# A change to a kernel

A Trainium2 kernel in raw Bass. Each change is traced through the code before it is run; then its result is given, and at the end why.

## The inputs

From the reference program:

~~~python
D_MODEL = 1024
BATCH = 1
SEQ = 1024
DEPTH = 2
GRID_W = 64
CTX_LEN = 256
HEAD_DIM = 64
GROUP_HEADS = 4
GROUP_WIDTH = GROUP_HEADS * HEAD_DIM
N_MIXERS = 4
MIX_WIDTH = N_MIXERS * GROUP_WIDTH
KV_HEADS = 2
KV_GROUPS = GROUP_HEADS // KV_HEADS
KV_WIDTH = KV_HEADS * HEAD_DIM
GDN_CONV = 3
GDN_CHUNK = 64
HGRN_CHUNK = 16
Q_BLOCK = 128
WINDOW = 128
ROPE_THETA = 10000.0
D_FF = 2816
FFN_CONV = 3
N_MOD = 6
EPS = 1e-6
NEG = -1e30
F32 = jnp.float32
IN_SIZES = (
    3 * GROUP_WIDTH,
    GROUP_WIDTH,
    2 * GROUP_HEADS,
    2 * GROUP_HEADS,
    GROUP_WIDTH,
    2 * KV_WIDTH,
    GROUP_WIDTH,
    2 * KV_WIDTH,
    GROUP_WIDTH,
    2 * GROUP_WIDTH,
    GROUP_WIDTH,
    GROUP_WIDTH,
)
IN_WIDTH = sum(IN_SIZES)
kernel_name = 'hybrid_parallel_heads_dit_block'
_drawn_inputs = setup_inputs
def setup_inputs(seed: int = 0) -> dict:
    key = jax.random.key(seed)
    ks = jax.random.split(key, 25)
    def normal(k, shape, scale):
        return jax.random.normal(k, shape, F32) * scale
    def gain(k, shape):
        return 1.0 + 0.05 * jax.random.normal(k, shape, F32)
    dt = jnp.exp(jax.random.uniform(ks[14], (DEPTH, 2, GROUP_HEADS), F32, math.log(1e-3), math.log(1e-1)))
    return {
        'x': normal(ks[0], (BATCH, SEQ, D_MODEL), 1.0),
        'c': normal(ks[1], (BATCH, D_MODEL), 1.0),
        'ctx': normal(ks[2], (BATCH, CTX_LEN, D_MODEL), 1.0),
        'c_ctx': normal(ks[3], (D_MODEL,), 1.0),
        'ada_w': normal(ks[4], (DEPTH, D_MODEL, N_MOD * D_MODEL), D_MODEL ** -0.5),
        'ada_b': normal(ks[5], (DEPTH, N_MOD * D_MODEL), 0.02),
        'norm_pre_mix': gain(ks[6], (DEPTH, D_MODEL)),
        'norm_post_mix': gain(ks[7], (DEPTH, D_MODEL)),
        'norm_pre_ffn': gain(ks[8], (DEPTH, D_MODEL)),
        'norm_post_ffn': gain(ks[9], (DEPTH, D_MODEL)),
        'w_in': normal(ks[10], (DEPTH, D_MODEL, IN_WIDTH), D_MODEL ** -0.5),
        'w_out': normal(ks[11], (DEPTH, MIX_WIDTH, D_MODEL), MIX_WIDTH ** -0.5),
        'gdn_conv_w': normal(ks[12], (DEPTH, GDN_CONV, 3 * GROUP_WIDTH), GDN_CONV ** -0.5),
        'gdn_a_log': jnp.log(jax.random.uniform(ks[13], (DEPTH, 2, GROUP_HEADS), F32, 1.0, 16.0)),
        'gdn_dt_bias': dt + jnp.log(-jnp.expm1(-dt)),
        'gdn_norm': gain(ks[15], (DEPTH, HEAD_DIM)),
        'attn_q_norm': gain(ks[16], (DEPTH, HEAD_DIM)),
        'attn_k_norm': gain(ks[17], (DEPTH, HEAD_DIM)),
        'swa_sink': normal(ks[18], (DEPTH, GROUP_HEADS), 0.5),
        'hgrn_lb_raw': normal(ks[19], (DEPTH, 2, GROUP_WIDTH), 0.5),
        'hgrn_norm': gain(ks[20], (DEPTH, HEAD_DIM)),
        'ffn_w_up': normal(ks[21], (DEPTH, D_MODEL, 2 * D_FF), D_MODEL ** -0.5),
        'ffn_conv_w': normal(ks[22], (DEPTH, FFN_CONV, 2 * D_FF), FFN_CONV ** -0.5),
        'ffn_conv_b': normal(ks[23], (DEPTH, 2 * D_FF), 0.02),
        'ffn_w_down': normal(ks[24], (DEPTH, D_FF, D_MODEL), D_FF ** -0.5),
    }
def setup_inputs(seed=0):
    import zlib
    import numpy as np
    out = dict(_drawn_inputs(seed))
    spreads = {}
    factors = {'gdn_norm': 2.953,
     'attn_q_norm': 8.0,
     'attn_k_norm': 8.0,
     'swa_sink': 59.076,
     'hgrn_lb_raw': 7.213,
     'hgrn_norm': 2.904,
     'ffn_conv_b': 4.096}
    for name, (base, spread) in spreads.items():
        noise = np.random.default_rng([zlib.crc32(name.encode()), seed]).standard_normal(out[name].shape)
        drawn = base * np.exp(spread * noise) if base else spread * noise
        out[name] = jnp.asarray(drawn.astype(out[name].dtype))
    for name, factor in factors.items():
        out[name] = (out[name] * factor).astype(out[name].dtype)
    return out
~~~

## The kernel

This version passes the check below. Parts that the changes do not touch are left out, as marked.

~~~python
from contextlib import ExitStack
import numpy as np
import concourse.bass as bass
from concourse import mybir
ALU = mybir.AluOpType
ACT = mybir.ActivationFunctionType
F32 = mybir.dt.float32
F32R = mybir.dt.float32r
U32 = mybir.dt.uint32
BF16 = mybir.dt.bfloat16
AX_X = mybir.AxisListType.X
P = 128
D_MODEL = 1024
SEQ = 1024
CTX = 256
T = SEQ + CTX
DEPTH = 2
HD = 64
# ... lines 19 to 22 left out
KF = D_FF // P
# ... lines 24 to 28 left out
T_HF, T_HI, T_BK, T_BV, T_CK, T_CV, T_GK, T_GV, T_GQ, T_Z, T_BQ, T_CQ, T_HQ, T_HG, T_BETA = (
# ... lines 30 to 32 left out
N_IN = 27
# ... lines 34 to 38 left out
V_GCONV = V_POST_FFN + KD
V_FCONV = V_GCONV + 18
V_FBIAS = V_FCONV + 3 * 2 * KF
V_GNORM = V_FBIAS + 2 * KF
V_QNORM = V_GNORM + 1
V_KNORM = V_QNORM + 1
V_HNORM = V_KNORM + 1
# ... lines 46 to 48 left out
V_SINK = V_LB + DEPTH * 4
# ... lines 50 to 53 left out
N_BLOCKS = ITEM_START[1] + N_IN * ITEM[1]
# ... lines 55 to 104 left out
class Chip:
    def __init__(self, nc):
        self.nc = nc
        self.count = 0
# ... lines 109 to 114 left out
    def sb(self, stack, name, shape, dt=F32, side=None):
        return stack.enter_context(self.nc.sbuf_tensor(f"{name}_{self.count}", shape, dt, side=side))
# ... lines 117 to 120 left out
    def banks(self, stack, name, n):
        return stack.enter_context(self.nc.psum_tensor(f"{name}_{self.count}", [P, n * 512], F32))
    def sem(self, stack, name):
        return stack.enter_context(self.nc.semaphore(f"{name}_{self.count}"))
    def sems(self, stack, name, n):
        return [self.sem(stack, f"{name}{i}") for i in range(n)]
    def mark(self, name):
        if name not in self.lent:
            if len(self.lent) == len(self.marks):
                self.marks.append(Mark(self.sem(self.whole, f"mark{len(self.marks)}")))
            self.lent[name] = self.marks[len(self.lent)]
        return self.lent[name]
# ... lines 133 to 136 left out
    def vec(self, col, n=1):
        return self.vecs[:, col:col + n]
# ... lines 139 to 144 left out
        self.sem, self.base = sem, 0
    def at(self, n):
        return self.base + n
def load_phase(k, a):
    with k.phase() as st:
        own_a, vecs_dve, diff_act, own_v = (k.sem(st, s) for s in ("own_a", "vecs_dve", "diff_act", "own_v"))
        vecs_in, x_in = k.sem(st, "vecs_in"), k.sem(st, "x_in")
        with k.nc.Block() as block:
# ... lines 153 to 163 left out
            def _(act):
# ... lines 165 to 167 left out
                for l in range(DEPTH):
                    act.activation(k.all_sink[:, l], k.all_vecs[:, l, V_SINK:V_SINK + H], ACT.Copy,
                                   scale=-float(HD ** 0.5))
# ... lines 171 to 220 left out
def row_factor(k, act, own, out, sums, width):
    act.activation(out, sums, ACT.Ln, scale=1.0 / width, bias=k.eps[:, 0:1]).then_inc(own, 1)
    act.wait_ge(own, 1)
    act.sem_inc(own, -1)
    act.activation(out, out, ACT.Exp, scale=-0.5).then_inc(own, 1)
    act.wait_ge(own, 1)
    act.sem_inc(own, -1)
class Norm:
    def __init__(self, k, st, n, m_shift, m_scale, sq, acc, r, ps, spill=None, ada=None):
        self.k, self.n, self.m_shift, self.m_scale = k, n, m_shift, m_scale
        self.sq, self.acc, self.r, self.ps, self.spill, self.ada = sq, acc, r, ps, spill, ada
        self.sq_full, self.sq_free = k.sems(st, "sq_full", 2), k.sems(st, "sq_free", 2)
        self.acc_pe, self.sum_act, self.root_dve = (k.sem(st, s) for s in ("acc_pe", "sum_act", "root_dve"))
        self.scaled, self.hi_dve, self.hi_pool = (k.sem(st, s) for s in ("scaled", "round_dve", "round_pool"))
        self.even_pe, self.odd_pe, self.spilled = k.sem(st, "even_pe"), k.sem(st, "odd_pe"), k.sem(st, "spilled")
        self.own_a, self.own_v, self.own_p = (k.sem(st, s) for s in ("norm_act", "norm_dve", "norm_pool"))
        self.ada_in = [k.mark(f"ada_in{i}") for i in range(KD)]
        self.cond_done, self.ada_done, self.rows_done, self.turned = (
            k.mark(s) for s in ("ada_cond", "ada_done", "ada_rows", "ada_turned"))
    def load_ada(self, eng, first):
        for i in range(first, KD, 2):
            eng.dma_start(self.ada_place(i), self.ada[:, i]).then_inc(self.ada_in[i].sem, 16)
    def close(self):
        if self.ada is not None:
            for m in self.ada_in + self.k.x_tiles:
                m.base += 16
            for m in (self.cond_done, self.ada_done, self.rows_done, self.turned):
                m.base += 1
    def sync(self, sp):
        if self.ada is not None:
            self.load_ada(sp, 0)
        if self.spill is not None:
            sp.dma_start(self.spill, self.k.xT[:, :, :]).then_inc(self.spilled, 16)
    def scalar(self, act, between):
        k, n, r = self.k, self.n, self.r
# ... lines 256 to 261 stand in the diff
            if t >= 2:
                act.wait_ge(self.sq_free[t % 2], 1)
                act.sem_inc(self.sq_free[t % 2], -1)
            act.activation(self.sq[:, t % 2, 0:n], k.xT[:, t, 0:n], ACT.Square).then_inc(self.sq_full[t % 2], 1)
        between()
        act.wait_ge(self.sum_act, 1)
        act.sem_inc(self.sum_act, -1)
        row_factor(k, act, self.own_a, r[:, 0:n], self.ps[:, 0:n], D_MODEL)
        act.sem_inc(self.root_dve, 1)
        if self.ada is not None:
            act.wait_ge(self.ada_done.sem, self.ada_done.at(1))
            for i, place in enumerate(self.ada_sums):
                ins = act.activation(self.ada_rows[:, i, :], place, ACT.Copy)
            ins.then_inc(self.rows_done.sem, 1)
# ... lines 276 to 293 left out
    def vector(self, dve, between):
# ... lines 295 to 324 left out
        dve.wait_ge(self.root_dve, 1)
# ... lines 326 to 376 left out
def split_products(pe, ps, w, rhs, n_k, n, ready=None):
# ... lines 378 to 387 left out
def input_projection_phase(k, a, layer):
    with k.phase() as st:
        w_hi = k.sb(st, "w_hi", [P, 2, KD, P], F32R)
        raw, w_lo = k.twin(st, "w_raw", [P, 2, KD, P])
        out = k.sb(st, "rows", [P, 2, T])
        sq, acc = k.sb(st, "sq", [P, 2, T]), k.sb(st, "acc", [P, T])
        ps = [k.banks(st, f"ps{s}", 3) for s in range(2)]
        w_in, w_free, hi_dve, w_pe = (k.sems(st, s, 2) for s in ("w_in", "w_free", "hi_dve", "w_pe"))
        ps_full, ps_free = k.sems(st, "ps_full", 2), k.sems(st, "ps_free", 2)
        out_free = k.sems(st, "out_free", 2)
        own_a, own_v, mix_in = k.sem(st, "own_a"), k.sem(st, "own_v"), k.sem(st, "mix_in")
        pairs = N_IN // 2
        first_tile = N_IN - 1
        n_own = SEQ if layer == DEPTH - 1 else T
        whole_pairs = T_GQ // 2
# ... lines 403 to 405 left out
        ada_in, ada_free = k.sems(st, "item_in", 2), k.sems(st, "item_free", 2)
# ... lines 407 to 416 left out
        def load(sp, s, tile):
            sp.wait_ge(w_free[s], 1)
            sp.sem_inc(w_free[s], -1)
            sp.dma_start(raw[:, s], a["w_in"][layer, tile]).then_inc(w_in[s], 16)
# ... lines 421 to 424 left out
        def round_weights(act, s):
            act.wait_ge(w_in[s], 16)
            act.sem_inc(w_in[s], -16)
            act.activation(w_hi[:, s], raw[:, s], ACT.Copy).then_inc(own_a, 1)
# ... lines 429 to 431 left out
        def rest_of_weights(dve, s):
            dve.wait_ge(hi_dve[s], 1)
            dve.sem_inc(hi_dve[s], -1)
            dve.tensor_tensor(w_lo[:, s], raw[:, s], w_hi[:, s].bitcast(F32), ALU.subtract).then_inc(own_v, 1)
# ... lines 436 to 443 left out
        def multiply(pe, s, n, ready=None):
            pe.wait_ge(w_pe[s], 1)
            pe.sem_inc(w_pe[s], -1)
# ... lines 447 to 453 stand in the diff
            if next_item is not None:
# ... lines 455 to 461 stand in the diff
            act.dma_start(k.rows[tile][:, 0:n], out[:, s, 0:n]).then_inc(out_free[s], 16)
            if more:
                round_weights(act, s)
        with k.nc.Block() as block:
            @block.sync
            def _(sp):
                norm.sync(sp)
                load(sp, 0, N_IN - 1)
# ... lines 470 to 473 left out
                with sp.Fori(0, pairs - 1) as i:
# ... lines 475 to 515 left out
            def _(act):
# ... lines 517 to 523 left out
                act.activation(k.cact[:, :, :], k.cact[:, :, :], ACT.Silu).then_inc(own_a, 1)
# ... lines 525 to 527 left out
                load_item(act, 0, first_tile)
                collect(act, 0, first_tile, T, next_item=0)
# ... lines 530 to 540 stand in the diff
                    act.wait_ge(ps_free[s], 1)
                    act.sem_inc(ps_free[s], -1)
# ... lines 543 to 545 left out
def residual_phase(k, y, x, n, m_gate, reload=None):
    with k.phase() as st:
        sq = k.sb(st, "sq", [P, 2, T])
        acc = k.sb(st, "acc", [P, T])
        r = k.sb(st, "r", [P, T])
        ps = k.banks(st, "ps", 3)
        sq_full, sq_free = k.sems(st, "sq_full", 2), k.sems(st, "sq_free", 2)
        acc_pe, sum_act, root_dve = (k.sem(st, s) for s in ("acc_pe", "sum_act", "root_dve"))
        own_a, own_v, x_in, scaled = (k.sem(st, s) for s in ("own_a", "own_v", "x_in", "scaled"))
        own_p, x_dve = k.sem(st, "own_p"), k.sem(st, "x_dve")
# ... lines 556 to 561 stand in the diff
                        act.sem_inc(sq_free[t % 2], -1)
                    act.activation(sq[:, t % 2, 0:n], y[:, t, 0:n], ACT.Square).then_inc(sq_full[t % 2], 1)
                act.wait_ge(sum_act, 1)
                act.sem_inc(sum_act, -1)
                row_factor(k, act, own_a, r[:, 0:n], ps[:, 0:n], D_MODEL)
                act.sem_inc(root_dve, 1)
            @block.vector
            def _(dve):
                for t in range(KD):
                    dve.wait_ge(sq_full[t % 2], 1)
                    dve.sem_inc(sq_full[t % 2], -1)
                    if t == 0:
                        ins = dve.tensor_copy(acc[:, 0:n], sq[:, 0, 0:n])
                    else:
                        ins = dve.tensor_tensor(acc[:, 0:n], acc[:, 0:n], sq[:, t % 2, 0:n], ALU.add)
# ... lines 577 to 590 left out
                dve.wait_ge(root_dve, 1)
                dve.sem_inc(root_dve, -1)
# ... lines 593 to 642 left out
def rows_phase(k, jobs, trig=None):
    with k.phase() as st:
        raw = k.sb(st, "raw", [P, 2, T])
        sq = k.sb(st, "sq", [P, 2, T])
        r = k.sb(st, "r", [P, 2, T])
        rot = k.sb(st, "rot", [P, SEQ]) if trig is not None else None
        ps = [k.banks(st, f"ps{s}", 3) for s in range(2)]
        ps_rot = k.banks(st, "ps_rot", 2)
        raw_in, raw_free = k.sems(st, "raw_in", 2), k.sems(st, "raw_free", 2)
        centre_dve, taps_act, y_dve, sq_pe, sum_act, root_dve = (
# ... lines 653 to 656 left out
        own_a, own_v = k.sem(st, "own_a"), k.sem(st, "own_v")
# ... lines 658 to 663 left out
        def scalar_front(act, s, job):
            act.wait_ge(raw_in[s], 16)
            act.sem_inc(raw_in[s], -16)
            if job.taps is not None:
                act.activation(job.dest, raw[:, s, :], ACT.Copy,
                               scale=k.vec(V_GCONV + 6 + job.taps)).then_inc(own_a, 1)
# ... lines 670 to 689 left out
        def scalar_back(act, s, job):
            if job.width is not None:
# ... lines 692 to 695 left out
                act.activation(r[:, s, :], ps[s][:, 0:T], ACT.Sqrt, scale=1.0 / job.width,
                               bias=k.eps[:, 0:1]).then_inc(own_a, 1)
# ... lines 698 to 756 left out
        def tensor_front(pe, s, job):
            if job.width is not None:
                pe.wait_ge(sq_pe, 1)
                pe.sem_inc(sq_pe, -1)
                for lo, w in SEGS:
                    mm = pe.matmul(ps[s][:, lo:lo + w], k.const(C_BLK), sq[:, s, lo:lo + w], start=True, stop=True)
                mm.then_inc(sum_act, 1)
# ... lines 764 to 784 left out
        with k.nc.Block() as block:
            @block.sync
            def _(sp):
                for j, job in enumerate(jobs):
# ... lines 789 to 791 left out
                    sp.dma_start(raw[:, j % 2, :], k.rows[job.tile]).then_inc(raw_in[j % 2], 16)
# ... lines 793 to 805 left out
                    dve.sem_inc(r_free[s], -1)
# ... lines 807 to 874 stand in the diff
        soft = k.sb(st, "soft", [HD, T])
        came, a_dve, v_act, own_a, own_v = (k.sem(st, s) for s in ("came", "a_dve", "v_act", "own_a", "own_v"))
        g = slice(G_ROW, G_ROW + 2 * H)
        with k.nc.Block() as block:
            @block.sync
            def _(sp):
# ... lines 881 to 886 stand in the diff
                act.wait_ge(own_a, 1)
                act.sem_inc(own_a, -1)
                act.sem_inc(a_dve, 1)
# ... lines 890 to 895 stand in the diff
                act.wait_ge(own_a, 1)
                act.sem_inc(own_a, -1)
                act.activation(soft[g, :], soft[g, :], ACT.Ln, bias=1.0).then_inc(own_a, 1)
# ... lines 899 to 925 left out
def gdn_rows_phase(k, qkv):
    with k.phase() as st:
        raw = k.sb(st, "raw", [P, 3, T])
        sq = k.sb(st, "sq", [P, 2, T])
        ps = [k.banks(st, f"ps{s}", 3) for s in range(2)]
        factors = k.sb(st, "factors", [P, 4, T])
        r = [factors[:, j, :] for j in range(4)]
        raw_in = [k.mark(f"conv_in{s}") for s in range(3)]
        centre_done, tap_done, side_done, silu_done, sq_done, sums_done, ln_done, root_done, unit_done = (
# ... lines 935 to 937 left out
        with k.nc.Block() as block:
            @block.sync
            def _(sp):
                for j in range(6):
                    if j >= 3:
                        sp.wait_ge(side_done.sem, side_done.at(2 * (j - 2)))
                    sp.dma_start(raw[:, j % 3, :], k.rows[T_GDN[j]]).then_inc(raw_in[j % 3].sem, 16)
            @block.scalar
            def _(act):
                def centre(j):
                    act.wait_ge(raw_in[j % 3].sem, raw_in[j % 3].at(16 * (j // 3 + 1)))
                    act.activation(qkv[:, j, :], raw[:, j % 3, :], ACT.Copy, scale=k.vec(V_GCONV + 6 + j))\
                        .then_inc(centre_done.sem, 1)
                def silu(j):
                    act.wait_ge(side_done.sem, side_done.at(2 * j + 2))
                    act.activation(qkv[:, j, :], qkv[:, j, :], ACT.Silu).then_inc(silu_done.sem, 1)
# ... lines 954 to 1008 left out
def gdn_mixer_phase(k, qkv, bg_rows, out, with_ctx):
    with k.phase() as st:
# ... lines 1011 to 1031 left out
        after = k.sb(st, "after", [P, 2, NT, H])
# ... lines 1033 to 1066 left out
        w_done, w_copied, masks_done = mk("w_done"), mk("w_copied"), mk("masks_done")
# ... lines 1068 to 1108 left out
        with k.nc.Block() as block:
# ... lines 1110 to 1414 left out
            def _(act):
# ... lines 1416 to 1478 left out
                def key_solve(i):
# ... lines 1480 to 1484 left out
                    act.activation(wtn[:, :, :, :].rearrange("q d a t -> q (d a t)"), DT[:, :], ACT.Copy,
                                   scale=-1.0).then_inc(w_copied.sem, 1)
# ... lines 1487 to 1512 left out
            def _(dve):
                def prologue():
# ... lines 1515 to 1523 left out
                    for n in range(1, batches, 2):
# ... lines 1525 to 1527 left out
                        shape = "q c h f -> q (c h f)" if n < 5 else "q c r a f -> q (c r a f)"
# ... lines 1529 to 1746 left out
        for ms, n in ((g_done, 1), (kk_done, 1), (nm_done, 1), (attn_done, 1), (nbd_done, 1), (m0_done, 1), (t0_done, 1),
# ... lines 1748 to 1750 left out
            for m in ms:
                m.base += n * steps
        for m in o_begun + o_done:
            m.base += outs_before(steps)
        for m in state_done:
            m.base += 2 * steps + 1
def gdn_group(k, with_ctx):
    with k.phase() as st:
        qkv = k.sb(st, "qkv", [P, 6, T])
        bg_rows = k.sb(st, "bg", [P, T])
# ... lines 1761 to 1767 stand in the diff
        chunks = 2 * NT
        row = chunks * P + HD
        raw = k.sb(st, "raw", [P, 2, T])
        kk = k.sb(st, "kk", [P, 2, 2, T])
# ... lines 1772 to 1779 left out
        states = [t.rearrange("q d (j m) -> q d j m", m=HD) for t in (raw[:, :, :], q)]
        pairs = [k.banks(st, f"pair{s}", 2) for s in range(3)]
# ... lines 1782 to 1784 left out
        blocks = NT if with_ctx else SEQ // P
        n = blocks * P
# ... lines 1787 to 1794 stand in the diff
            k.mark(m) for m in ("dve_merged act_merged turn_done turn_taken add_done tots_done chunk_part gathered out_done "
                             "out_added").split())
        state_done = [k.mark(f"state_done{d}") for d in both]
        def keys_of(a, d):
            return kk[:, a, d, :].rearrange("q (c m) -> q c m", m=HD)
# ... lines 1800 to 1848 left out
        def wait_products(eng, a, l, g):
            eng.wait_ge(lv_done.sem, lv_done.at(lv_order.index((a, l, g)) + 1))
# ... lines 1851 to 1878 stand in the diff
                        w = 4 if g < 2 else 2
                        act.wait_ge(turn_done.sem, turn_done.at(m + 1))
                        act.activation(place[:, 4 * g:4 * g + w, :],
                                       turned[m % 2][:, 0:w * P].rearrange("q (c m) -> q c m", m=P), ACT.Copy)\
                            .then_inc(turn_taken.sem, 1)
                def gather(a, l):
                    for g in both:
# ... lines 1886 to 1888 left out
                        else:
                            act.wait_ge(rows_done.sem, rows_done.at(2 * a + 2))
# ... lines 1891 to 1893 left out
                        for d in both:
                            ins = act.activation(side(into[:, first:first + 10], l, d),
                                                 side(keys_of(a, d)[:, first:first + 10], l, d), ACT.Copy)
                        ins.then_inc(gathered.sem, 1)
                def widest(a):
                    for g, (c0, w) in enumerate(groups):
# ... lines 1900 to 1903 left out
                        for r in both:
                            for x in both:
                                keys = slice(HD * r + 32 * x, HD * r + 32 * x + 32)
# ... lines 1907 to 1922 stand in the diff
                widest(0)
# ... lines 1924 to 1933 left out
            def _(dve):
                def rows(a):
# ... lines 1936 to 1949 stand in the diff
                    ins.then_inc(started.sem, 1)
                    dve.tensor_tensor(o[:, a, 0:n], kk[:, a, 0, 0:n], kk[:, a, 1, 0:n], ALU.add).then_inc(diag_in.sem, 1)
                    dve.wait_ge(diag_in.sem, diag_in.at(2 * a + 1))
                    dve.tensor_tensor(o[:, a, 0:n], o[:, a, 0:n], q[:, a, 0:n], ALU.mult).then_inc(diag_in.sem, 1)
# ... lines 1954 to 1960 stand in the diff
                    first, last = 10 * g, min(10 * g + 10, 2 * blocks)
# ... lines 1962 to 2007 left out
                dve.memset(attn[:, :, :, :, :], 0.0).then_inc(clear_done.sem, 1)
# ... lines 2009 to 2011 left out
                ins.then_inc(masks_done.sem, 1)
                rows(0)
                start(0)
                diagonal(0)
                dve.wait_ge(clear_done.sem, clear_done.at(1))
                dve.wait_ge(masks_done.sem, masks_done.at(1))
                merge(0, 0)
                merge(0, 1)
                merge(0, 2)
# ... lines 2021 to 2027 stand in the diff
                for l in (3, 4):
# ... lines 2029 to 2033 left out
                dve.wait_ge(zero_done.sem, zero_done.at(1))
# ... lines 2035 to 2047 left out
            def _(pool):
                def scale(a, l, g):
# ... lines 2050 to 2063 left out
                for a in range(2):
                    pool.wait_ge(rows_done.sem, rows_done.at(2 * a + 2))
# ... lines 2066 to 2074 left out
            def _(pe):
# ... lines 2076 to 2103 left out
                def turns(first, src):
                    for g in range(3):
                        m = first + g
                        if m >= 2:
                            pe.wait_ge(turn_taken.sem, turn_taken.at(m - 1))
                        for c in range(4 * g, min(4 * g + 4, NT)):
# ... lines 2110 to 2116 stand in the diff
                    turns(6 + 6 * a + 3 * d, lambda c: kk[:, a, d, c * P:(c + 1) * P])
                def additions(a, d, g):
# ... lines 2119 to 2179 left out
                    for d in both:
                        additions(1, d, g)
# ... lines 2182 to 2189 stand in the diff
            m.base += count
        for m in state_done:
            m.base += 38
def hgrn_group(k, with_ctx):
# ... lines 2194 to 2200 stand in the diff
        ps = [k.banks(st, f"ps{s}", 3) for s in range(2)]
        ps_rot = k.banks(st, "ps_rot", 2)
        raw = [k.oT[:, i, :] for i in (0, 1, 4, 5)]
        squares = k.sb(st, "squares", [P, 2, T])
        sq = [squares[:, i, :] for i in range(2)]
        r = [k.oT[:, 2, :], k.oT[:, 3, :], squares[:, 1, :]]
        raw_in = [k.mark(f"raw_in{j}") for j in range(4)]
        sq_done, sums_done, ln_done, root_done, y_done = (
            k.mark(n) for n in ("sq_done", "sums_done", "ln_done", "root_done", "y_done"))
        rot_done, rot_taken, cos_done, roped, vt_done, vo_done = (
            k.mark(n) for n in ("rot_done", "rot_taken", "cos_done", "roped", "vt_done", "vo_done"))
        hi_done, lo_dve, lo_pool, dup_in, zero_done = (
            k.mark(n) for n in ("hi_done", "lo_dve", "lo_pool", "dup_in", "zero_done"))
        cos, sin = table[:, 3 * P:3 * P + SEQ], table[:, 3 * P + SEQ:]
# ... lines 2215 to 2217 left out
        with k.nc.Block() as block:
            @block.sync
            def _(sp):
                for j in range(4):
                    sp.dma_start(raw[j], k.rows[tiles[j]]).then_inc(raw_in[j].sem, 16)
# ... lines 2223 to 2232 left out
            def _(act):
                def square(j):
                    act.wait_ge(raw_in[j].sem, raw_in[j].at(16))
                    if j == 2:
                        act.wait_ge(sums_done.sem, sums_done.at(1))
                    act.activation(sq[j % 2], raw[j], ACT.Square).then_inc(sq_done.sem, 1)
                def factor(j):
                    act.wait_ge(sums_done.sem, sums_done.at(min(j + 2, 3) if j == 2 else j + 1))
                    act.activation(r[j], ps[j % 2][:, 0:T], ACT.Ln, scale=1.0 / HD, bias=k.eps[:, 0:1])\
                        .then_inc(ln_done.sem, 1)
                    act.wait_ge(ln_done.sem, ln_done.at(j + 1))
                    act.activation(r[j], r[j], ACT.Exp, scale=-0.5).then_inc(root_done.sem, 1)
# ... lines 2245 to 2253 left out
                for g in range(2):
                    act.activation(VO[:, g, :, 0:HD],
                                   ps[1][:, 0:T].rearrange("p (c f) -> p c f", f=P)[:, :, HD * g:HD * (g + 1)],
                                   ACT.Copy).then_inc(vo_done.sem, 1)
                act.wait_ge(roped.sem, roped.at(1))
                for g in range(2):
                    act.activation(KA[own_rows[g], g, :], raw[0][own_rows[g], :], ACT.Copy).then_inc(hi_done.sem, 1)
# ... lines 2261 to 2391 left out
def attention_phase(k, QA, QB, KA, KB, VO, oT_tile, window, table, with_ctx):
    with k.phase() as st:
# ... lines 2394 to 2407 left out
        count = len(blocks)
        first_unit = [sum(len(b.units) for b in blocks[:n]) for n in range(count + 1)]
        scale = HD ** -0.5
# ... lines 2411 to 2428 left out
        with k.nc.Block() as block:
# ... lines 2430 to 2504 left out
            def _(act):
# ... lines 2506 to 2513 left out
                def rows(n):
# ... lines 2515 to 2520 left out
                    if window:
                        if n >= 3:
                            act.wait_ge(den_done.sem, den_done.at(n - 2))
                        for e, h in enumerate(b.heads):
                            at = slice(e * b.width, (e + 1) * b.width)
                            ins = act.activation(sinks[HD:P, n % 3, at], mrow[o:o + HD, at], ACT.Exp,
                                                 scale=scale, bias=k.vecs[o:o + HD, V_SINK + h:V_SINK + h + 1])
# ... lines 2528 to 2645 left out
    def mark(self, name):
        return self.k.mark(name)
# ... lines 2648 to 2740 left out
        at = 256 * (s % 2)
# ... lines 2742 to 2753 left out
        act.activation(self.factor2_of(s), self.factor2_of(s), ACT.Exp, scale=-0.5).then_inc(r2_done.sem, 1)
# ... lines 2755 to 2786 left out
def segment_products(pe, place, w, rhs, cols, n_k, wait=None):
# ... lines 2788 to 2794 left out
def mix_out_ffn_phase(k, a, layer, n):
    with k.phase() as st:
# ... lines 2797 to 2810 left out
        ps = [k.banks(st, f"ps{s}", 3) for s in range(2)]
        spare = k.banks(st, "spare", 2)
        sums = [spare[:, 0:512], spare[:, 512:1024]]
        def over(name, shape, offset, dt=F32):
# ... lines 2815 to 2876 left out
        def sync_group(sp, j, first=False, last=False):
# ... lines 2878 to 2949 left out
        def centre(act, j, u, s):
# ... lines 2951 to 2959 left out
            act.activation(y[:, s, 0:n], ps[s][:, 0:n], ACT.Identity, scale=k.taps[:, s, 1:2],
                           bias=k.taps[:, s, 3:4]).then_inc(own["act"], 1)
# ... lines 2962 to 2964 left out
        def scalar_group(act, j, parity, first=False, last=False):
            for u in range(FG):
                more = u == 0 or not last
# ... lines 2968 to 3074 left out
        with k.nc.Block() as block:
# ... lines 3076 to 3101 left out
            def _(pe):
# ... lines 3103 to 3117 left out
                with pe.Fori(0, N_FG // 2) as i:
# ... lines 3119 to 3123 left out
            def _(act):
                def round_o(s, t):
                    act.activation(k.hi[:, t, cols(s)], k.oT[:, t, cols(s)], ACT.Copy).then_inc(o_hi_done.sem, 1)
                def evict(i):
                    s, p, t = instances[i]
                    act.wait_ge(out_done.sem, out_done.at(i + 1))
                    if s >= 2:
# ... lines 3131 to 3136 stand in the diff
                    evict(i)
                    if p == 1:
# ... lines 3139 to 3283 left out
        for m, count in ((w_hi_done, len(loads)), (w_lo_done, len(loads)), (o_hi_done, end), (o_lo_done, end),
                         (out_done, end), (evicted, end), (spilled, 16 * (last + 1))):
# ... lines 3286 to 3295 left out
def build(nc, a):
    k = Chip(nc)
    with ExitStack() as st:
        k.whole = st
        k.rows = nc.dram_tensor("rows", (N_IN, P, T), F32).ap()
# ... lines 3301 to 3305 left out
        k.eps = k.sb(st, "eps", [P, 1])
# ... lines 3307 to 3315 left out
        for layer in range(DEPTH):
            with_ctx = layer < DEPTH - 1
# ... lines 3318 to 3340 left out
def layouts(x, c, ctx, c_ctx, ada_w, ada_b, norm_pre_mix, norm_post_mix, norm_pre_ffn, norm_post_ffn,
# ... lines 3342 to 3349 left out
    ada = np.asarray(ada_w).transpose(0, 2, 1).reshape(-1, P, D_MODEL)
    ada = np.concatenate([ada, np.zeros((N_BLOCKS - len(ada), P, D_MODEL), ada.dtype)])
# ... lines 3352 to 3363 left out
        for at in (0, 512):
# ... lines 3365 to 3371 left out
        for col, vec in ((V_PRE_MIX, norm_pre_mix), (V_POST_MIX, norm_post_mix), (V_PRE_FFN, norm_pre_ffn),
                         (V_POST_FFN, norm_post_ffn)):
# ... lines 3374 to 3377 left out
        for col, vec in ((V_GNORM, gdn_norm), (V_QNORM, attn_q_norm), (V_KNORM, attn_k_norm), (V_HNORM, hgrn_norm)):
# ... lines 3379 to 3403 left out
~~~

## The check

Each version is built for the chip and then run in the instruction-level simulator with its race detector on. The run must end, and the outputs must be finite and agree with the reference within bounds. A version can fail by a data race, a semaphore race, a deadlock, NaN or inf, wrong values, a read of memory that it has not written, or a refusal by the build. The simulator fills memory that was never written with NaN and refuses most reads of bytes that still belong to an earlier tile. The race detector takes semaphore waits and drains, with what follows from them, as order. Queue order serves between TensorE's matmuls and transposes, except in the row-tile case below; on another engine it does not order a compute instruction's write after an earlier compute instruction's read, whatever the distance. It also counts as data races, when nothing orders them, two engines on one PSUM bank and 32-partition quadrant, reads included; two matmuls from different row tiles of one tiling mode into one bank and quadrant; and two Pool instructions in which different Q7 cores both read or both write the same 16 partitions, the cores being counted from each operand's start partition. A wait on an engine's compute instruction covers its earlier compute instructions. Most reads of SBUF or PSUM bytes last written under another tensor's name are refused, padding included.

## Change 1, to the kernel above

~~~diff
--- before.py
+++ after.py
@@ -256,6 +256,9 @@
         if self.ada is not None:
             self.load_ada(act, 1)
             act.activation(k.cond[:, :, :], k.cond[:, :, :], ACT.Silu).then_inc(self.cond_done.sem, 1)
+            act.preload_act_table_set("natural_log_exp_and_others")
+        if self.ada is None:
+            act.preload_act_table_set("natural_log_exp_and_others")
         for t in range(KD):
             if self.ada is not None:
                 act.wait_ge(k.x_tiles[t].sem, k.x_tiles[t].at(16))
@@ -447,7 +450,7 @@
             pe.wait_ge(ps_free[s], 1)
             pe.sem_inc(ps_free[s], -1)
             split_products(pe, ps[s], (w_hi[:, s], w_lo[:, s]), (k.hi, k.lo), KD, n, ready).then_inc(ps_full[s], 1)
-        def collect(act, s, tile, n, more=True, next_item=None):
+        def collect(act, s, tile, n, more=True, next_item=None, func=ACT.Copy):
             act.wait_ge(ps_full[s], 1)
             act.sem_inc(ps_full[s], -1)
             act.sem_inc(w_free[s], 1)
@@ -455,7 +458,7 @@
                 load_item(act, 1 - s, next_item)
             act.wait_ge(out_free[s], 16)
             act.sem_inc(out_free[s], -16)
-            act.activation(out[:, s, 0:n], ps[s][:, 0:n], ACT.Copy).then_inc(own_a, 1)
+            act.activation(out[:, s, 0:n], ps[s][:, 0:n], func).then_inc(own_a, 1)
             act.wait_ge(own_a, 1)
             act.sem_inc(own_a, -1)
             act.sem_inc(ps_free[s], 1)
@@ -530,11 +533,11 @@
                 with act.Fori(0, whole_pairs) as i:
                     collect(act, 1, i * 2, T, next_item=i * 2 + 1)
                     collect(act, 0, i * 2 + 1, T, next_item=i * 2 + 2)
-                with act.Fori(0, pairs - whole_pairs - 1) as i:
-                    collect(act, 1, i * 2 + T_GQ, n_own, next_item=i * 2 + (T_GQ + 1))
-                    collect(act, 0, i * 2 + (T_GQ + 1), n_own, next_item=i * 2 + (T_GQ + 2))
-                collect(act, 1, N_IN - 3, n_own, more=False, next_item=N_IN - 2)
-                collect(act, 0, N_IN - 2, n_own, more=False)
+                for tile in range(T_GQ, N_IN - 3):
+                    func = ACT.Silu if tile in (T_Z, T_Z + 1, T_HQ, T_HQ + 1) else ACT.Copy
+                    collect(act, 1 - tile % 2, tile, n_own, next_item=tile + 1, func=func)
+                collect(act, 1, T_HG, n_own, more=False, next_item=T_HG + 1, func=ACT.Silu)
+                collect(act, 0, T_HG + 1, n_own, more=False, func=ACT.Silu)
                 for s in range(2):
                     act.wait_ge(w_free[s], 1)
                     act.sem_inc(w_free[s], -1)
@@ -556,6 +559,7 @@
         with k.nc.Block() as block:
             @block.scalar
             def _(act):
+                act.preload_act_table_set("natural_log_exp_and_others")
                 for t in range(KD):
                     if t >= 2:
                         act.wait_ge(sq_free[t % 2], 1)
@@ -807,68 +811,54 @@
             @block.tensor
             def _(pe):
                 in_steps(lambda s, job: tensor_front(pe, s, job), lambda s, job: tensor_back(pe, s, job))
-def gate_phase(k, pairs, oT_tile, z_tile, gain_col, n):
+def gate_phase(k, o, oT_tile, z_tile, gain_col, n):
     with k.phase() as st:
         z = k.sb(st, "z", [P, 2, T])
         sq = k.sb(st, "sq", [P, 2, T])
         r = k.sb(st, "r", [P, 2, T])
+        gated = k.sb(st, "gated", [P, 2, T])
         ps = [k.banks(st, f"ps{s}", 3) for s in range(2)]
-        z_in = k.sems(st, "z_in", 2)
-        o_act, sq_pe, sum_act, root_dve = (k.sem(st, s) for s in ("o_act", "sq_pe", "sum_act", "root_dve"))
-        own_a, own_v = k.sem(st, "own_a"), k.sem(st, "own_v")
+        z_in, sq_done, sum_done, ln_done, root_done, gain_done, gated_done, closed = (
+            k.mark(m) for m in "z_in sq_done sum_done ln_done root_done gain_done gated_done closed".split())
         with k.nc.Block() as block:
             @block.sync
             def _(sp):
                 for s in range(2):
-                    sp.dma_start(z[:, s, 0:n], k.rows[z_tile + s][:, 0:n]).then_inc(z_in[s], 16)
+                    sp.dma_start(z[:, s, 0:n], k.rows[z_tile + s][:, 0:n]).then_inc(z_in.sem, 16)
+                sp.wait_ge(z_in.sem, z_in.at(32))
             @block.scalar
             def _(act):
                 for s in range(2):
-                    act.wait_ge(z_in[s], 16)
-                    act.sem_inc(z_in[s], -16)
-                    act.activation(z[:, s, 0:n], z[:, s, 0:n], ACT.Silu).then_inc(own_a, 1)
-                    act.wait_ge(own_a, 1)
-                    act.sem_inc(own_a, -1)
+                    act.activation(sq[:, s, 0:n], o[:, s, 0:n], ACT.Square).then_inc(sq_done.sem, 1)
+                act.preload_act_table_set("natural_log_exp_and_others")
                 for s in range(2):
-                    if pairs.shape[1] == 2:
-                        act.wait_ge(o_act, 1)
-                        act.sem_inc(o_act, -1)
-                    act.activation(sq[:, s, 0:n], pairs[:, 0, s, 0:n], ACT.Square).then_inc(own_a, 1)
-                    act.wait_ge(own_a, 1)
-                    act.sem_inc(own_a, -1)
-                    act.sem_inc(sq_pe, 1)
-                for s in range(2):
-                    act.wait_ge(sum_act, 1)
-                    act.sem_inc(sum_act, -1)
-                    row_factor(k, act, own_a, r[:, s, 0:n], ps[s][:, 0:n], HD)
-                    act.sem_inc(root_dve, 1)
+                    act.wait_ge(sum_done.sem, sum_done.at(s + 1))
+                    act.activation(r[:, s, 0:n], ps[s][:, 0:n], ACT.Ln, scale=1.0 / HD, bias=k.eps[:, 0:1]).then_inc(ln_done.sem, 1)
+                    act.wait_ge(ln_done.sem, ln_done.at(s + 1))
+                    act.activation(r[:, s, 0:n], r[:, s, 0:n], ACT.Exp, scale=-0.5).then_inc(root_done.sem, 1)
             @block.tensor
             def _(pe):
                 for s in range(2):
-                    pe.wait_ge(sq_pe, 1)
-                    pe.sem_inc(sq_pe, -1)
+                    pe.wait_ge(sq_done.sem, sq_done.at(s + 1))
                     for lo, w in SEGS[0:2 if n == SEQ else 3]:
                         mm = pe.matmul(ps[s][:, lo:lo + w], k.const(C_BLK), sq[:, s, lo:lo + w], start=True, stop=True)
-                    mm.then_inc(sum_act, 1)
+                    mm.then_inc(sum_done.sem, 1)
             @block.vector
             def _(dve):
-                for s in range(2 if pairs.shape[1] == 2 else 0):
-                    dve.tensor_tensor(pairs[:, 0, s, :], pairs[:, 0, s, :], pairs[:, 1, s, :], ALU.add)\
-                        .then_inc(own_v, 1)
-                    dve.wait_ge(own_v, 1)
-                    dve.sem_inc(own_v, -1)
-                    dve.sem_inc(o_act, 1)
                 for s in range(2):
-                    dve.wait_ge(root_dve, 1)
-                    dve.sem_inc(root_dve, -1)
-                    dve.scalar_tensor_tensor(pairs[:, 0, s, 0:n], pairs[:, 0, s, 0:n], k.vec(gain_col),
-                                             r[:, s, 0:n], ALU.mult, ALU.mult).then_inc(own_v, 1)
-                    dve.wait_ge(own_v, 1)
-                    dve.sem_inc(own_v, -1)
-                    dve.tensor_tensor(k.oT[:, oT_tile + s, 0:n], pairs[:, 0, s, 0:n], z[:, s, 0:n], ALU.mult)\
-                        .then_inc(own_v, 1)
-                    dve.wait_ge(own_v, 1)
-                    dve.sem_inc(own_v, -1)
+                    dve.tensor_scalar(gated[:, s, 0:n], o[:, s, 0:n], k.vec(gain_col), None, ALU.mult).then_inc(gain_done.sem, 1)
+                dve.wait_ge(z_in.sem, z_in.at(32))
+                for s in range(2):
+                    dve.wait_ge(gain_done.sem, gain_done.at(s + 1))
+                    dve.tensor_tensor(gated[:, s, 0:n], gated[:, s, 0:n], z[:, s, 0:n], ALU.mult).then_inc(gated_done.sem, 1)
+                for s in range(2):
+                    dve.wait_ge(gated_done.sem, gated_done.at(s + 1))
+                    dve.wait_ge(root_done.sem, root_done.at(s + 1))
+                    dve.tensor_tensor(k.oT[:, oT_tile + s, 0:n], gated[:, s, 0:n], r[:, s, 0:n], ALU.mult).then_inc(closed.sem, 1)
+                dve.wait_ge(closed.sem, closed.at(2))
+        for m in (sq_done, sum_done, ln_done, root_done, gain_done, gated_done, closed):
+            m.base += 2
+        z_in.base += 32
 def decay_rows_phase(k, bg):
     with k.phase() as st:
         lin = k.sb(st, "lin", [HD, T])
@@ -881,6 +871,7 @@
                 sp.dma_start(bg[:, :], k.rows[T_BETA][0:HD]).then_inc(came, 16)
             @block.scalar
             def _(act):
+                act.preload_act_table(ACT.Sigmoid)
                 act.wait_ge(came, 16)
                 act.sem_inc(came, -16)
                 act.activation(lin[g, :], bg[g, :], ACT.Identity, bias=k.vecs[g, V_DTB:V_DTB + 1]).then_inc(own_a, 1)
@@ -890,6 +881,7 @@
                 act.activation(bg[0:2 * H, :], bg[0:2 * H, :], ACT.Sigmoid).then_inc(own_a, 1)
                 act.wait_ge(own_a, 1)
                 act.sem_inc(own_a, -1)
+                act.preload_act_table_set("natural_log_exp_and_others")
                 act.wait_ge(v_act, 1)
                 act.sem_inc(v_act, -1)
                 act.activation(soft[g, :], soft[g, :], ACT.Exp).then_inc(own_a, 1)
@@ -1761,7 +1753,7 @@
         decay_rows_phase(k, bg_rows[0:HD, :])
         gdn_rows_phase(k, qkv)
         gdn_mixer_phase(k, qkv, bg_rows, k.oT[:, 0:2, :], with_ctx)
-    gate_phase(k, k.oT[:, 0:2, :].unsqueeze(1), 0, T_Z, V_GNORM, T if with_ctx else SEQ)
+    gate_phase(k, k.oT[:, 0:2, :], 0, T_Z, V_GNORM, T if with_ctx else SEQ)
 def hgrn_mixer_phase(k, o, with_ctx):
     with k.phase() as st:
         f, q, v = k.oT[:, 0:4, :], k.oT[:, 4:6, :], k.oT[:, 6:8, :]
@@ -1787,8 +1779,9 @@
         groups = [(0, 5), (5, blocks - 5)]
         widths = [(0, 1024)] + ([(1024, n - 1024)] if n > 1024 else [])
         raw_in = [k.mark(f"raw_in{s}") for s in both]
-        v_in, sig_done, rows_done, clear_done, masks_done, zero_done = (
-            k.mark(m) for m in "v_in sig_done rows_done clear_done masks_done zero_done".split())
+        v_in, q_in = ([k.mark(f"{m}{a}") for a in range(2)] for m in ("v_in", "q_in"))
+        sig_done, rows_done, clear_done, masks_done, zero_done = (
+            k.mark(m) for m in "sig_done rows_done clear_done masks_done zero_done".split())
         diag_in, started, queries_scaled, diag_done, diag_read, step_done, lv_done = (
             k.mark(m) for m in "diag_in started queries_scaled diag_done diag_read step_done lv_done".split())
         dve_merged, act_merged, turn_done, turn_taken, add_done, tots_done, chunk_part, gathered, out_done, out_added = (
@@ -1851,28 +1844,22 @@
         with k.nc.Block() as block:
             @block.sync
             def _(sp):
-                order_in = [T_HF + 2 * d + a for a in range(2) for d in range(2)]
-                order_in = [order_in[0], order_in[1], T_HQ, order_in[2], order_in[3], T_HQ + 1]
                 for a in range(2):
-                    for e in range(3):
-                        j = 3 * a + e
-                        if j >= 2:
-                            sp.wait_ge(sig_done.sem, sig_done.at(j - 1))
-                        sp.dma_start(raw[:, j % 2, :], k.rows[order_in[j]]).then_inc(raw_in[j % 2].sem, 16)
-                        if e == 1:
-                            sp.dma_start(v[:, a, :], k.rows[T_HI + a]).then_inc(v_in.sem, 16)
-                sp.wait_ge(v_in.sem, v_in.at(32))
+                    for d in range(2):
+                        if a:
+                            sp.wait_ge(sig_done.sem, sig_done.at(d + 1))
+                        sp.dma_start(raw[:, d, :], k.rows[T_HF + 2 * d + a]).then_inc(raw_in[d].sem, 16)
+                    sp.dma_start(q[:, a, :], k.rows[T_HQ + a]).then_inc(q_in[a].sem, 16)
+                    sp.dma_start(v[:, a, :], k.rows[T_HI + a]).then_inc(v_in[a].sem, 16)
+                for a in range(2):
+                    sp.wait_ge(v_in[a].sem, v_in[a].at(16))
             @block.scalar
             def _(act):
                 def gates(a, d):
-                    j, u = 3 * a + d, 2 * d + a
-                    act.wait_ge(raw_in[j % 2].sem, raw_in[j % 2].at(16 * (j // 2 + 1)))
-                    act.activation(f[:, u, :], raw[:, j % 2, :], ACT.Sigmoid)
-                    act.activation(kk[:, a, d, :], raw[:, j % 2, :], ACT.Sigmoid, scale=-1.0).then_inc(sig_done.sem, 1)
-                def query(a):
-                    j = 3 * a + 2
-                    act.wait_ge(raw_in[j % 2].sem, raw_in[j % 2].at(16 * (j // 2 + 1)))
-                    act.activation(q[:, a, :], raw[:, j % 2, :], ACT.Silu).then_inc(sig_done.sem, 1)
+                    u = 2 * d + a
+                    act.wait_ge(raw_in[d].sem, raw_in[d].at(16 * (a + 1)))
+                    act.activation(f[:, u, :], raw[:, d, :], ACT.Sigmoid)
+                    act.activation(kk[:, a, d, :], raw[:, d, :], ACT.Sigmoid, scale=-1.0).then_inc(sig_done.sem, 1)
                 def turns(first, place):
                     for g in range(3):
                         m = first + g
@@ -1907,16 +1894,15 @@
                                 cols = slice(32 * (1 - x), 32 * (1 - x) + 32)
                                 ins = act.activation(attn[keys, a, :, c0:c0 + w, cols], src[keys, :, :, cols], ACT.Copy)
                         ins.then_inc(act_merged.sem, 1)
+                act.preload_act_table(ACT.Sigmoid)
                 for d in both:
                     gates(0, d)
-                query(0)
                 turns(0, vt[:, 0])
                 gather(0, 0)
                 gates(1, 0)
                 gather(0, 1)
                 gates(1, 1)
                 gather(0, 2)
-                query(1)
                 turns(3, vt[:, 1])
                 for l in (3, 4, 5):
                     gather(0, l)
@@ -1936,14 +1922,14 @@
                     for d in both:
                         u = 2 * d + a
                         one_less = k.lb[:, 4 + u:5 + u]
-                        dve.wait_ge(sig_done.sem, sig_done.at(3 * a + d + 1))
+                        dve.wait_ge(sig_done.sem, sig_done.at(2 * a + d + 1))
                         dve.tensor_scalar(kk[:, a, d, :], kk[:, a, d, :], one_less, None, ALU.mult)
                         dve.tensor_scalar(f[:, u, :], f[:, u, :], one_less, k.lb[:, u:u + 1], ALU.mult, ALU.add)\
                             .then_inc(rows_done.sem, 1)
                 def start(a):
                     by_chunk = "q (c m) -> q c m"
                     dve.wait_ge(rows_done.sem, rows_done.at(2 * a + 2))
-                    dve.wait_ge(sig_done.sem, sig_done.at(3 * a + 3))
+                    dve.wait_ge(q_in[a].sem, q_in[a].at(16))
                     for d in both:
                         ins = dve.tensor_tensor(queries_of(a, d), q[:, a, :].rearrange(by_chunk, m=HD),
                                                 f[:, 2 * d + a, :].rearrange(by_chunk, m=HD), ALU.mult)
@@ -1954,7 +1940,7 @@
                 def diagonal(a):
                     for e, (lo, w) in enumerate(widths):
                         dve.wait_ge(diag_done.sem, diag_done.at(len(widths) * a + e + 1))
-                        dve.wait_ge(v_in.sem, v_in.at(16 * (a + 1)))
+                        dve.wait_ge(v_in[a].sem, v_in[a].at(16))
                         dve.tensor_tensor(o[:, a, lo:lo + w], place_of("diag", a, e)[:, 0:w], v[:, a, lo:lo + w], ALU.mult)\
                             .then_inc(diag_read.sem, 1)
                 def scale_queries(a, l, g):
@@ -2021,7 +2007,7 @@
                 rows(1)
                 start(1)
                 diagonal(1)
-                dve.wait_ge(sig_done.sem, sig_done.at(6))
+                dve.wait_ge(sig_done.sem, sig_done.at(4))
                 for a in range(2):
                     ins = dve.memset(states[a][:, :, 0, :], 0.0)
                 ins.then_inc(zero_done.sem, 1)
@@ -2110,7 +2096,7 @@
                             mm = pe.transpose(turned[m % 2][:, (c - 4 * g) * P:(c - 4 * g + 1) * P], src(c), k.const(C_IDENT))
                         mm.then_inc(turn_done.sem, 1)
                 def values(a):
-                    pe.wait_ge(v_in.sem, v_in.at(16 * (a + 1)))
+                    pe.wait_ge(v_in[a].sem, v_in[a].at(16))
                     turns(3 * a, lambda c: v[:, a, c * P:(c + 1) * P])
                 def keys(a, d):
                     pe.wait_ge(step_done.sem, step_done.at(steps_of(a, PAIRS - 1, 1)))
@@ -2182,8 +2168,10 @@
                 for g in both:
                     output(1, g)
         for m in raw_in:
-            m.base += 48
-        for m, count in ((v_in, 32), (sig_done, 6), (rows_done, 4), (clear_done, 1), (masks_done, 1), (zero_done, 1),
+            m.base += 32
+        for m in v_in + q_in:
+            m.base += 16
+        for m, count in ((sig_done, 4), (rows_done, 4), (clear_done, 1), (masks_done, 1), (zero_done, 1),
                          (diag_in, 4), (started, 2), (queries_scaled, 24), (diag_done, 2 * len(widths)), (diag_read, 2 * len(widths)),
                          (step_done, 24), (lv_done, 24), (dve_merged, 20), (act_merged, 4), (turn_done, 18),
                          (turn_taken, 18), (add_done, 8), (tots_done, 12), (chunk_part, 4), (gathered, 24), (out_done, 4), (out_added, 4)):
@@ -2194,7 +2182,7 @@
     with k.phase() as st:
         o = k.sb(st, "mixed_h", [P, 1, 2, T])
         hgrn_mixer_phase(k, o[:, 0], with_ctx)
-        gate_phase(k, o, 6, T_HG, V_HNORM, T if with_ctx else SEQ)
+        gate_phase(k, o[:, 0], 6, T_HG, V_HNORM, T if with_ctx else SEQ)
 def attention_rows_phase(k, tiles, normed, table, QA, QB, KA, KB, VO):
     with k.phase() as st:
         rot = k.sb(st, "rot", [P, 2, SEQ])
@@ -3131,6 +3119,7 @@
                         act.wait_ge(x_added.sem, x_added.at(8 * s - 8))
                     act.activation(mixed[s % 2][:, t, 0:segs[s][1]], place_of(i), ACT.Copy).then_inc(evicted.sem, 1)
                     ref.square1(act, s, p, place_of(i))
+                act.preload_act_table_set("natural_log_exp_and_others")
                 for t in tiles:
                     round_o(0, t)
                 for i, (s, p, t) in enumerate(instances):
~~~

### Trace

1. Hunks, grouped:
 - `Norm.scalar`: a table preload after the `cond` Silu, or alone without `ada`.
 - `collect`: a `func` argument replaces ACT.Copy for `ps[s]` to `out[:, s]`.
 - Projection scalar block: the second `Fori` and the last two calls become a Python loop plus two calls.
 - `residual_phase`, `decay_rows_phase`, `mix_out_ffn_phase`: preloads.
 - `gate_phase`: takes `o`, adds `gated` [P,2,T], uses eight marks, drops the Silu of `z` and the pair add.
 - `gdn_group` and `hgrn_group`: the matching argument.
 - `hgrn_mixer_phase`: `q` arrives by DMA on `q_in[a]`, `v_in` becomes two marks, `query` goes, `sig_done` counts 4, `raw_in` counts 32.

2. Tile numbers. The sizes give HF 0-3, HI 4-5, BK 6, BV 7, CK 8, CV 9, GK 10-11, GV 12-13, GQ 14-15, Z 16-17, BQ 18-19, CQ 20-21, HQ 22-23, HG 24-25, BETA 26, if each name follows the printed order and takes its width. `N_IN = 27` agrees. So `T_GQ // 2` = 7 and `pairs` = 13.

3. Collect loop by hand. Old: `Fori(0, 5)` covers tiles 14..23, slot 1 for even, slot 0 for odd, then 24 in slot 1 and 25 in slot 0. New: `range(T_GQ, N_IN - 3)` is 14..23 and `1 - tile % 2` gives 14→1, 15→0, 19→0, 23→0. `next_item` runs 15..24, then 25, then none, as before. `more=True` holds for ten calls, and both tails have False. Every increment of `w_free`, `ps_free` and `out_free` keeps its count, so the other engines' unchanged loops still match. Integer tiles and items were already passed in `collect(act, 0, first_tile, T, next_item=0)`.

4. Are the Silus moved exactly once? Z and HG were activated in `gate_phase` (`ACT.Silu` on `z`, removed), and HQ in `query` (removed). The producer now applies Silu to 16, 17, 22, 23 in the loop and to 24, 25 after it. BETA (26) and the others stay Copy. Silu from PSUM to fp32 SBUF is a legal ScalarE operation. In layer 1 `n_own` is 1024, while `q` loads all 1280 columns; columns 1024.. hold layer 0's activated values, written with n = T, so they are written and finite. The old code activated the same layer 0 values after reading them.

5. Table preloads. Could a preload leave a wrong table for a later function? The Trainium skill's ScalarE page says that a missing function gives wrong results, and that the compiler back end puts a load before each activation that needs one. Ln and Exp share `natural_log_exp_and_others`. A preload touches no tensor and no semaphore. Whether the builder checks its placement is not shown.

6. Gate phase, ScalarE and TensorE. Squares of `o[:, 0]` and `o[:, 1]` give `sq_done` 1, 2. TensorE waits for s+1, writes `ps[s]`, and gives `sum_done` 1, 2. ScalarE waits for s+1, does Ln into `r`, waits for `ln_done` s+1, then Exp gives `root_done` s+1. `ps[0]` and `ps[1]` are separate three-bank tensors, so reading one while the other is written touches no common bank.

7. Gate phase, VectorE. `gated = o * gain` increments `gain_done` 1, 2. The in-place multiply by `z` follows `z_in.at(32)` and `gain_done.at(s + 1)`. The last multiply follows `gated_done.at(s + 1)` and `root_done.at(s + 1)`. Every same-engine read after write has a semaphore.

8. In the GDN call `o` is `k.oT[:, 0:2]`, which the last multiply overwrites. Is ScalarE's Square read of `o[:, s]` finished? `root_done` s+1 comes from a later ScalarE instruction, and a wait covers earlier ones. VectorE's own gain read is covered by `gain_done`. The write after read is ordered. In the HGRN call `o[:, 0]` of [P,1,2,T] is [P,2,T], and the output is tiles 6-7, free after the mixer. The removed pair add ran only for `pairs.shape[1] == 2`, which neither caller met.

9. Mark totals: seven marks get 2 each and `z_in` gets 2 × 16 = 32, matching the base additions. Could the next borrower of a mark meet a late increment? `sp.wait_ge(z_in.sem, z_in.at(32))` and `closed.at(2)` close the DMA and the last VectorE write. Each of the others has a consumer waiting for 2. How `lent` is reset is left out; with exact bases either rule works.

10. Space. `gated` adds 2·1280·4 = 10240 B, so the gate holds 40960 B. In the HGRN group the mixer, under the same `o`, holds `raw` 10240, `kk` 20480, `vt` about 10240, and `attn` besides. That is already more than 40960, and it fitted. GDN's inner set runs beside `qkv` (30720) and `bg` (5120), with `raw`, `sq` and `factors` (15360 + 10240 + 20480) in its rows phase, so it exceeds the gate too.

11. HGRN loads. a=0: `raw[0]`, `raw[1]`, `q[0]`, `v[0]` go out without a wait. a=1: `raw[0]` is reloaded after `sig_done` 1 and `raw[1]` after 2. The increment sits on the second Sigmoid, so both reads of the row are covered. `gates(0, d)` waits for 16 and `gates(1, d)` for 32. At most one DMA per `raw_in[d]` is in flight, so the counts cannot mix. `v_in[0]` and `v_in[1]` are now separate, which matters because v[1] may be in flight beside v[0].

12. Consumers of the counts. `rows(a)` waits for 2a+d+1: 1, 2, then 3, 4, matching ScalarE's order gates(0,0), (0,1), (1,0), (1,1). `start(a)` waits for `q_in[a].at(16)` before reading `q[:, a]`, the first printed read. `diagonal` and `values` wait on `v_in[a]`.

13. Zeroing of states. `states[0]` is on `raw`; `sig_done.at(4)` says that all four pairs of reads are done, and those reads followed every raw DMA. `states[1]` is on `q`, once written by ScalarE and now by DMA. Does `sig_done.at(4)` leave the q DMA loose? VectorE passed both `q_in` waits in `start(0)` and `start(1)`. Its own reads of `q` precede `diag_in` 2a+2, and `diagonal(1)` waits for `diag_done`, whose TensorE products consume that `o`; TensorE's wait line is left out. That chain is unchanged.

14. Deadlock. ScalarE does gates(0,0), gates(0,1) on the first loads, then `turns(0)`, which needs only v[0] and TensorE. SP's later waits need `sig_done` 1 and 2, already given by then. gates(1,1) still precedes `gather(0, 2)`. Removing `query` removes its waits and its two `sig_done` increments, and the waits on `sig_done` are recounted to match. No cycle appears.

15. Mixer totals: `raw_in` 2 × 16 = 32, `v_in` and `q_in` 16 each, `sig_done` 4: equal to the additions. SP waits for both `v_in`, VectorE for both `q_in`, ScalarE for `raw_in` 32. The mixer needs three more marks than before; it holds 30 in all, and the GDN mixer's full list is left out.

16. Weighing: no printed line fails. The riskiest new access is the DMA into `q` (oT tiles 4-5), closed by `dve.wait_ge(q_in[a].sem, q_in[a].at(16))`. Next is the in-place write of `k.oT` in the gate, closed by `root_done`. The remaining risk is in preload calls and lines left out. The forecast is a pass.

Verdict before the run: it passes the check (chance of passing: 86 in 100).

### Result

The version passed the check. It also gave the right result on a Trainium2 chip.

## Why change 1 passed

A near version failed with a semaphore race:

~~~text
SemaphoreRace: SP (I-1456) increments semaphore 155:mark2_3 from 32 to 48 and is not ordered after PE (I-2157)'s wait for it >= 32, which can be met by SP (I-1450) (incremented it to 32) and also by this update: on hardware the wait may pass after either.
~~~

From that version to this one (the hunks that bear on the fault; one other is left out):

~~~diff
--- before.py
+++ after.py
@@ -1780,6 +1780,7 @@
         widths = [(0, 1024)] + ([(1024, n - 1024)] if n > 1024 else [])
         raw_in = [k.mark(f"raw_in{s}") for s in both]
-        v_in, q_in, sig_done, rows_done, clear_done, masks_done, zero_done = (
-            k.mark(m) for m in "v_in q_in sig_done rows_done clear_done masks_done zero_done".split())
+        v_in, q_in = ([k.mark(f"{m}{a}") for a in range(2)] for m in ("v_in", "q_in"))
+        sig_done, rows_done, clear_done, masks_done, zero_done = (
+            k.mark(m) for m in "sig_done rows_done clear_done masks_done zero_done".split())
         diag_in, started, queries_scaled, diag_done, diag_read, step_done, lv_done = (
             k.mark(m) for m in "diag_in started queries_scaled diag_done diag_read step_done lv_done".split())
@@ -1849,7 +1850,8 @@
                             sp.wait_ge(sig_done.sem, sig_done.at(d + 1))
                         sp.dma_start(raw[:, d, :], k.rows[T_HF + 2 * d + a]).then_inc(raw_in[d].sem, 16)
-                    sp.dma_start(q[:, a, :], k.rows[T_HQ + a]).then_inc(q_in.sem, 16)
-                    sp.dma_start(v[:, a, :], k.rows[T_HI + a]).then_inc(v_in.sem, 16)
-                sp.wait_ge(v_in.sem, v_in.at(32))
+                    sp.dma_start(q[:, a, :], k.rows[T_HQ + a]).then_inc(q_in[a].sem, 16)
+                    sp.dma_start(v[:, a, :], k.rows[T_HI + a]).then_inc(v_in[a].sem, 16)
+                for a in range(2):
+                    sp.wait_ge(v_in[a].sem, v_in[a].at(16))
             @block.scalar
             def _(act):
@@ -1939,5 +1941,5 @@
                     for e, (lo, w) in enumerate(widths):
                         dve.wait_ge(diag_done.sem, diag_done.at(len(widths) * a + e + 1))
-                        dve.wait_ge(v_in.sem, v_in.at(16 * (a + 1)))
+                        dve.wait_ge(v_in[a].sem, v_in[a].at(16))
                         dve.tensor_tensor(o[:, a, lo:lo + w], place_of("diag", a, e)[:, 0:w], v[:, a, lo:lo + w], ALU.mult)\
                             .then_inc(diag_read.sem, 1)
@@ -2095,5 +2097,5 @@
                         mm.then_inc(turn_done.sem, 1)
                 def values(a):
-                    pe.wait_ge(v_in.sem, v_in.at(16 * (a + 1)))
+                    pe.wait_ge(v_in[a].sem, v_in[a].at(16))
                     turns(3 * a, lambda c: v[:, a, c * P:(c + 1) * P])
                 def keys(a, d):
@@ -2168,5 +2170,7 @@
         for m in raw_in:
             m.base += 32
-        for m, count in ((v_in, 32), (q_in, 32), (sig_done, 4), (rows_done, 4), (clear_done, 1), (masks_done, 1), (zero_done, 1),
+        for m in v_in + q_in:
+            m.base += 16
+        for m, count in ((sig_done, 4), (rows_done, 4), (clear_done, 1), (masks_done, 1), (zero_done, 1),
                          (diag_in, 4), (started, 2), (queries_scaled, 24), (diag_done, 2 * len(widths)), (diag_read, 2 * len(widths)),
                          (step_done, 24), (lv_done, 24), (dve_merged, 20), (act_merged, 4), (turn_done, 18),
~~~

The easiest place to break was the pair of `v` loads in `hgrn_mixer_phase`. SP issues the load of `v[:, 1]` after `sp.wait_ge(sig_done.sem, sig_done.at(d + 1))`, at most 2. ScalarE gives those counts in `gates(0, 0)` and `gates(0, 1)`, which show nothing about TensorE's wait for `v[:, 0]`.

The near version put both loads on one `v_in`, and `values(0)` waited for `v_in.at(16)`. The message has PE waiting for >= 32 while SP (I-1450) raises the mark to 32 and SP (I-1456) to 48. With a base of 16 these are likely the loads for a = 0 and a = 1, and `pe.wait_ge(v_in.sem, v_in.at(16 * (a + 1)))` with a = 0. The message reports an increment that is not ordered after a wait that it can meet; it is a race because nothing orders it after the increments that the wait counted either. The skill's DMA page gives the hazard: engine completions of a later DMA can fill the count of an earlier one.

Here `.then_inc(v_in[a].sem, 16)` and `pe.wait_ge(v_in[a].sem, v_in[a].at(16))` leave one DMA per mark, and each base grows by 16. The kernel before the change also shared one `v_in` and issued the second load after `sig_done.at(3)`. There the third `sig_done` came from `query(0)`, after its wait for the HQ load that SP had issued behind `v[:, 0]`.

The trace in hindsight. The forecast was right. Step 11 decided it: "`v_in[0]` and `v_in[1]` are now separate, which matters because v[1] may be in flight beside v[0]", the very hazard in the near version's message; steps 12 and 15 follow the waits and bases.

Recounted: ten looped `collect` calls, seven gate marks at 2 each, 40960 B in the gate, 30 marks in the mixer, three more than before. Step 2 guessed the tile map from the printed order. Step 10 took the size of `vt` and the presence of `attn` on left-out lines. Step 13 left TensorE's wait before the `q` clearing unseen. The pass settles for the checker that the build accepts the preloads, that the space and semaphores suffice, and that the states are cleared in order.

To carry over. When a change moves DMA loads earlier or drops waits between them, check for each shared semaphore whether the second load's increment is ordered after every wait meant for the first alone, or after the first load's increment; if neither, give each load in flight its own semaphore, with matching base counts, or let every wait take the total, as `z_in.at(32)` does.
